# A change to a kernel

A Trainium2 kernel in raw Bass. Each change is traced through the code before it is run; then its result is given, and at the end why.

## The inputs

From the reference program:

~~~python
D_MODEL = 1024
BATCH = 1
SEQ = 256
DEPTH = 2
GRID_W = 64
CTX_LEN = 256
BLOCK = 128
ROPE_BASE = 10000.0
EPS = 1e-6
NEG_INF = -1e30
DA_HEADS = 4
DA_DIM = 32
DA_VDIM = 2 * DA_DIM
HY_WIDTH = 256
HY_SHORT = 3
HY_BANDS = 16
HY_EMB = 1 + 2 * HY_BANDS
HY_FF = 64
HY_SHIFT = 0.05
HY_FAST_DECAY = 0.3
HY_SLOW_DECAY = 1.5
HY_TARGET = 1e-2
WA_HEADS = 4
WA_KV_HEADS = 2
WA_GROUP = WA_HEADS // WA_KV_HEADS
WA_DIM = 64
WINDOW = 128
CF_WIDTH = 256
CF_TAPS = 31
N_BRANCH = 4
BRANCH_W = 256
N_GROUPS = 4
EXP_PER_GROUP = 4
N_EXPERTS = N_GROUPS * EXP_PER_GROUP
TOP_K = 2
D_EXPERT = 512
MOE_BLOCK = 256
OFF_A = 0
W_A = 4 * DA_HEADS * DA_DIM + DA_HEADS * DA_VDIM
OFF_B = OFF_A + W_A
W_B = 3 * HY_WIDTH
OFF_C = OFF_B + W_B
W_C = (WA_HEADS + 2 * WA_KV_HEADS) * WA_DIM
OFF_D = OFF_C + W_C
W_D = 2 * CF_WIDTH
OFF_G = OFF_D + W_D
D_IN = OFF_G + N_BRANCH * D_MODEL
kernel_name = 'hybrid_diffusion_trunk'
~~~

The reference program's inputs, by name, type and shape:

~~~text
x: float32 [1, 256, 1024]
c: float32 [1, 1024]
ctx: float32 [1, 256, 1024]
c_ctx: float32 [1024]
w_mod: float32 [2, 1024, 6144]
b_mod: float32 [2, 6144]
norm1_g: float32 [2, 1024]
norm2_g: float32 [2, 1024]
w_in: float32 [2, 1024, 6656]
b_gate: float32 [2, 4096]
da_qn: float32 [2, 32]
da_kn: float32 [2, 32]
da_lam: float32 [2, 4, 32]
da_subln: float32 [2, 64]
hy_conv_w: float32 [2, 3, 768]
hy_conv_b: float32 [2, 768]
hf_w1: float32 [2, 33, 64]
hf_b1: float32 [2, 64]
hf_w2: float32 [2, 64, 64]
hf_b2: float32 [2, 64]
hf_w3: float32 [2, 64, 64]
hf_b3: float32 [2, 64]
hf_w4: float32 [2, 64, 512]
hf_freq: float32 [2, 64]
hy_bias: float32 [2, 256]
wa_qn: float32 [2, 64]
wa_kn: float32 [2, 64]
wa_sink: float32 [2, 4]
cf_dw_w: float32 [2, 31, 256]
cf_dw_b: float32 [2, 256]
cf_ln_g: float32 [2, 256]
cf_ln_b: float32 [2, 256]
w_branch: float32 [2, 4, 256, 1024]
w_out: float32 [2, 1024, 1024]
w_rg: float32 [2, 1024, 4]
b_rg: float32 [2, 4]
w_re: float32 [2, 1024, 16]
b_re: float32 [2, 16]
w1: float32 [2, 16, 1024, 512]
w3: float32 [2, 16, 1024, 512]
w2: float32 [2, 16, 512, 1024]
~~~

## The kernel

This version passes the check below. Parts that the changes do not touch are left out, as marked.

~~~python
import math
from contextlib import ExitStack
import concourse.bass as bass
from concourse import mybir
import numpy as np
ALU = mybir.AluOpType
ACT = mybir.ActivationFunctionType
AX = mybir.AxisListType
F32 = mybir.dt.float32
I32 = mybir.dt.int32
U32 = mybir.dt.uint32
P = 128
D = 1024
KD = D // P
DEPTH = 2
SEQ = 256
TILES = 4
EPS = 1e-6
NEG = -1e30
NE = 16
PAIRS = NE // 2
HALF = P // 2
SIDE = HALF // 2
FE = 512
# ... lines 25 to 27 left out
BANKS = 8
# ... lines 29 to 37 left out
NR = 344
# ... lines 39 to 44 left out
def constants():
# ... lines 46 to 92 left out
    rank = np.tile(np.arange(4, 0, -1.0), (P, 1))
    before = (i[:, None] < i[None]) / 256.0
    expert = np.tile(np.arange(NE, dtype=f), (P, 1))
# ... lines 96 to 102 stand in the diff
    at, off = {}, 0
    for n, a in parts.items():
        at[n] = (off, a.shape[1])
        off += a.shape[1]
    return np.concatenate(list(parts.values()), 1).astype(np.float32), at
# ... lines 108 to 110 left out
def live(l):
    return TILES if l < DEPTH - 1 else 2
def with_side(l):
    return live(l) == TILES
def room(l):
    return HALF + (SIDE if with_side(l) else 0)
def more_blocks(l):
    return -(-(live(l) * P - room(l)) // P)
SIDE_AT = P * PAIRS
MORE_AT = SIDE_AT + HALF * PAIRS
MORE_MAX = max(more_blocks(l) for l in range(DEPTH)) * NE * P
# ... lines 122 to 151 left out
    out = [("S", ("sq", l, n, t)) for t in tiles]
    out += [("V", ("rstd", l, n, tiles[0], tiles[-1] + 1))]
    out += [("S" if t % 2 else "V", ("xn", l, n, t)) for t in tiles]
    return out
def normed_with(l, n, t):
    last = live(l) - 1
# ... lines 158 to 163 left out
def layer_order(l):
    tt = live(l)
# ... lines 166 to 169 left out
        first = [mod_steps(l, [c]) for c in range(4)]
# ... lines 171 to 239 left out
        steps = mod_steps(l + 1, [c])
# ... lines 241 to 249 left out
        for hf in range(2):
# ... lines 251 to 261 left out
    for t in range(tt):
        for hf in range(2):
            o += [("T", ("hb", l, t, hf)), ("S", ("hbout", l, t, hf))]
        o += [("S", ("hstore", l, t))]
    o += [("T", ("rank", l)), ("V", ("slots", l)), ("T", ("list", l)), ("V", ("list", l))]
# ... lines 267 to 279 stand in the diff
    kind, l, rest = name[0], name[1], name[2:]
    if kind == "mod":
        return [("wmod", l, rest[0])]
    if kind in ("zD", "zAq", "zAk", "zC"):
# ... lines 284 to 295 left out
ORDER = [("S", ("silu", 0))] + [s for l in range(DEPTH) for s in layer_order(l)]
# ... lines 297 to 299 left out
    last = {c: n for n in STEPS["T"] for c in chunks_of(n)}
    chunks = list(dict.fromkeys(c for n in STEPS["T"] for c in chunks_of(n)))
    first = {}
# ... lines 303 to 305 left out
    held, places, before = [None] * RING, [], []
# ... lines 307 to 315 left out
CHUNKS, PLACE, BEFORE = plan_ring()
CHUNK_AT = {name: i for i, (name, _) in enumerate(CHUNKS)}
def loads_before(i):
    return sum(PAIRS if CHUNKS[j][0][0] in ("w1", "w3", "w2") else 1
               for j in range(i) if PLACE[j] == PLACE[i])
def readers(name):
    kind, l, rest = name[0], name[1], name[2:]
    one = {"mod": ("S", "modrow"), "modT": ("V", "modcol"),
           "zB": ("S", "zBout"), "hf": ("V", "hfarg"), "hf4": ("V", "hfwin"), "fnorm": ("V", "fnorms"),
           "fdft": ("S", "fdftout"), "lnmean": ("V", "xc"), "lnvar": ("V", "lnv"), "vxT": ("S", "vxTout"),
           "dft": ("S", "dftout"), "idft": ("V", "hyout"), "gate": ("S", "gtanh"), "br": ("V", "gmul"),
           "zAq": ("S", "zAqout"), "zAk": ("S", "zAkout"), "zC": ("S", "zCout"),
# ... lines 328 to 334 stand in the diff
    if kind == "modB":
# ... lines 336 to 342 left out
    if kind in ("sA", "sC"):
# ... lines 344 to 350 left out
    at = {s: i for i, s in enumerate(ORDER)}
# ... lines 352 to 355 left out
def build_trunk(nc, xin, ccol, const, cols, rows, hfw, wr, wmod, win, wbr, wout, w1, w3, w2, out):
    with ExitStack() as ctx:
        def sb(name, shape, dt=F32):
            return ctx.enter_context(nc.sbuf_tensor(name, shape, dt))
        def sem(name):
            return ctx.enter_context(nc.semaphore(name))
# ... lines 362 to 371 left out
        yT = sb("yT", [P, 2, 2, 512])
# ... lines 373 to 405 left out
        def part(t, at, *shape):
            size = int(np.prod(shape))
            ap = t[:, at:at + size]
            if len(shape) == 2:
                return ap.rearrange("p (a b) -> p a b", a=shape[0])
            if len(shape) == 3:
                return ap.rearrange("p (a b c) -> p a b c", a=shape[0], b=shape[1])
            return ap
# ... lines 414 to 421 left out
        hf = part(m, 4096, 2, 512)
# ... lines 423 to 430 left out
        gbc = part(m, 0, 2, D)
# ... lines 432 to 434 left out
        uT = part(m, 4608, 4, P)
        eth = part(m, 5120, FE)
        es = part(m, 5632, FE)
        ysb = part(m, 6144, D)
# ... lines 439 to 441 left out
        pick = part(m, 7552, 2, TILES * NE)
        both = part(m, 7952, TILES + 2, NE)
# ... lines 444 to 448 left out
        pw = part(m, 7872, 2, TILES)
        slotf = part(m, 7896, 4, TILES)
        idx = part(m, 7912, 4 * TILES).bitcast(U32)
        tok = part(m, 7928, TILES).bitcast(U32)
        lst = part(m, 7932, NE).bitcast(U32)
        at_rank = part(m, 4096, 2 * TILES, P + HALF)
        token_of = part(m, 5632, 2, TILES * NE)
        idx1 = part(m, 7948, 1).bitcast(U32)
# ... lines 457 to 462 stand in the diff
        sqd = part(n_, 3192, 2, 512)
# ... lines 464 to 466 left out
        diag = part(n_, 2048, 2 * TILES, P)
        yn = part(n_, 4096, 256)
        ynq = part(n_, 4352, 256)
        zero = sb("zero", [P, (MORE_AT + MORE_MAX) // P])
        y2 = hT[:, :, :].rearrange("p k n -> p (k n)").rearrange("p (t d) -> p t d", t=4)
        xn = wide[:, :].rearrange("p (t d) -> p t d", t=4)
        acc = wide[:, :].rearrange("p (k n) -> p k n", k=KD)
        ps = ctx.enter_context(nc.psum_tensor("ps", [P, BANKS, 512], F32))
# ... lines 475 to 480 stand in the diff
        ident = c("ident")
# ... lines 482 to 489 left out
        def bank(name):
            return ps[:, bank_of(name), :]
        tensor_done, vector_done, scalar_done, pool_done = (
            sem("tensor_done"), sem("vector_done"), sem("scalar_done"), sem("pool_done"))
# ... lines 494 to 504 left out
        list_cleared = sem("list_cleared")
        h2_stored = sem("h2_stored")
        list_scattered = [sem(f"list_scattered{l}") for l in range(DEPTH)]
        waited = sem("waited")
# ... lines 509 to 521 left out
        uT_ready = sem("uT_ready")
        down_low = sem("down_low")
        down_high = sem("down_high")
# ... lines 525 to 530 stand in the diff
        side_gate_done = sem("side_gate_done")
        side_gate_part = sem("side_gate_part")
# ... lines 533 to 547 left out
        more_index = [sem(f"more_index{l}") for l in range(DEPTH)]
        more_gathered = [sem(f"more_gathered{l}") for l in range(DEPTH)]
        more_tensor = [sem(f"more_tensor{l}") for l in range(DEPTH)]
# ... lines 551 to 556 stand in the diff
        def vector(*name):
            return COUNT["V"][name]
# ... lines 559 to 571 left out
        def assignments(eng, l):
            eng.wait_ge(vector_done, vector("rows", l))
# ... lines 574 to 582 left out
        def _(sp):
# ... lines 584 to 592 left out
            for i, (name, _) in enumerate(CHUNKS):
# ... lines 594 to 602 left out
                if name[0] in experts_weights:
# ... lines 604 to 607 left out
                    if name[0] == "w1":
                        sp.wait_ge(tensor_done, tensor("yC", l, live(l) - 1))
# ... lines 610 to 612 left out
                    sp.wait_ge(tensor_done, tensor("hb", l, live(l) - 1, 1))
                    sp.dma_start(odd_at["w3"], w3[l, 1]).then_inc(odd_landed["w3"], 16)
                    sp.wait_ge(h2_stored, 16 * (live(l) + l * live(0)))
                    sp.dma_start(odd_at["w2"], w2[l, 1]).then_inc(odd_landed["w2"], 16)
                    at = {w: (chunk((w, l)), chunk_landed[PLACE[CHUNK_AT[(w, l)]]])
# ... lines 618 to 620 left out
                    with sp.Fori(1, PAIRS) as e:
                        for w in ("w1", "w3", "w2"):
                            sp.wait_ge(last_reader(w, l), base + e)
                            sp.dma_start(at[w][0], pairs_of[w][l, e, 0]).then_inc(at[w][1], 16)
                            sp.dma_start(odd_at[w], pairs_of[w][l, e, 1]).then_inc(odd_landed[w], 16)
                    count = assignments(sp, l)
                    with sp.If(count > room(l)):
                        sp.wait_ge(last_reader("w2", l), base + PAIRS)
                        with sp.Fori(0, more_blocks(l)) as b:
                            with sp.Fori(0, NE) as e:
                                sp.dma_start(at["w1"][0], w1[l, e]).then_inc(more_landed[l], 16)
# ... lines 632 to 641 stand in the diff
                    sp.wait_ge(y_gathered[live(0) - 1], 32)
                src = source[name[0]][name[1], name[2]]
# ... lines 644 to 658 left out
        def _(pe):
# ... lines 660 to 666 left out
            for n, name in enumerate(STEPS["T"]):
# ... lines 668 to 930 left out
                elif kind == "rank":
                    pe.wait_ge(vector_done, vector("picks", l))
                    T = live(l)
                    pe.matmul(b[:, 0:(T + 1) * NE], c("mean"), both[:, 0:T + 1, :], start=True, stop=False,
                              skip_group_check=True)
                    for q in range(2, T + 1):
                        pe.matmul(b[:, q * NE:(T + 1) * NE], c("mean"), both[:, 1:T + 2 - q, :], start=False, stop=False,
                                  skip_group_check=True)
                    last = pe.matmul(b[:, 0:(T + 1) * NE], c("before"), both[:, 1:T + 2, :], start=False, stop=True,
                                     skip_group_check=True)
                    last.then_inc(tensor_done, 1)
                elif kind == "list":
                    pe.wait_ge(vector_done, vector("slots", l))
                    choices = [(q, t) for q in range(2) for t in range(live(l))]
                    for i, (q, t) in enumerate(choices):
# ... lines 946 to 951 stand in the diff
                    for i, (q, t) in enumerate(choices):
                        last = pe.matmul(b[0:HALF, 0:NE], at_rank[:, q * TILES + t, P:P + HALF],
                                         token_of[:, q, t * NE:(t + 1) * NE],
                                         start=(i == 0), stop=(i == len(choices) - 1))
                    last.then_inc(tensor_done, 1)
                elif kind == "experts":
# ... lines 958 to 960 left out
                    base = l * PAIRS
# ... lines 962 to 967 stand in the diff
                        pe.wait_ge(place[w], first[w] + e * 16)
# ... lines 969 to 978 left out
                    def both_halves(bnk, left, even, odd, cols_, n_k):
                        for k in range(n_k):
                            pe.matmul(ps[0:HALF, bnk, :], left[:, k, 0:HALF], even[:, k, cols_],
                                      start=(k == 0), stop=(k == n_k - 1), skip_group_check=True)
                            last = pe.matmul(ps[HALF:P, bnk, :], left[:, k, HALF:P], odd[:, k, cols_],
                                             start=(k == 0), stop=(k == n_k - 1), skip_group_check=True)
                        return last
                    def four_quarters(bnk, left, quarters):
                        for k in range(4):
                            for g, (weights, k0, rows_, cols_) in enumerate(quarters):
                                last = pe.matmul(ps[SIDE * g:SIDE * (g + 1), bnk, :], left[:, k0 + k, rows_:rows_ + SIDE],
                                                 weights[:, k0 + k, cols_], start=(k == 0), stop=(k == 3),
                                                 skip_group_check=True)
                        return last
# ... lines 993 to 998 stand in the diff
                        if behind_first(l, e):
# ... lines 1000 to 1005 stand in the diff
                            pe.wait_ge(side_xT_ready, e + 1)
                            if behind_first(l, e):
# ... lines 1008 to 1013 stand in the diff
                                pe.wait_ge(y_high, base + e)
                            four_quarters(6, side_xT, split_k(wu, wu2)).then_inc(side_up_done, 1)
# ... lines 1016 to 1022 stand in the diff
                        for f in range(4):
                            last = pe.transpose(ps[:, 2, f * HALF:(f + 1) * HALF], side_u[:, f * P:(f + 1) * P],
                                                ident[0:HALF, 0:HALF])
                        last.then_inc(side_u_turned, 1)
                    def down(e, more):
                        pe.wait_ge(uT_ready, base + e + 1)
# ... lines 1029 to 1040 stand in the diff
                                pe.wait_ge(side_xT_ready, e + 2)
                            low, high = slice(0, FE), slice(FE, D)
                            four_quarters(7, side_uT, [(wd, 0, 0, low), (wd2, 0, SIDE, low), (wd, 0, 0, high),
                                                       (wd2, 0, SIDE, high)]).then_inc(side_down_done, 1)
                    def pair(e, more):
                        gate_and_up(e)
                        if more:
                            pe.wait_ge(tokens_gathered, e * 16 + 16 * (base + 2))
                            turn_tokens()
                        turn_u(e)
                        if side and more:
                            pe.wait_ge(side_gathered, e * 16 + 32)
                            pe.wait_ge(side_gate_sum, e + 1)
                            turn_side()
                        down(e, more)
                    pe.wait_ge(tokens_gathered, 16 * (base + 1))
                    turn_tokens()
                    if side:
                        pe.wait_ge(side_gathered, 16)
# ... lines 1060 to 1069 stand in the diff
                            pe.wait_ge(more_gathered[l], n_block * 16 + 16)
                            for k in range(KD):
                                last = pe.transpose(ps[:, k // 4, (k % 4) * P:(k % 4 + 1) * P], xg[:, k * P:(k + 1) * P], ident)
                            last.then_inc(more_tensor[l], 1)
                            pe.wait_ge(more_vector[l], n_block * 4 + 1)
                            pe.wait_ge(more_landed[l], n_block * 48 + 48)
                            for w, bnk in ((wg, 2), (wu, 3)):
                                for k in range(KD):
                                    last = pe.matmul(ps[:, bnk, :], xgT[:, k, :], w[:, k, :], start=(k == 0), stop=(k == KD - 1))
# ... lines 1079 to 1092 stand in the diff
                    raise KeyError(kind)
        @block.scalar
        def _(act):
            act.wait_ge(cond_landed, 16)
            for n, name in enumerate(STEPS["S"]):
# ... lines 1098 to 1289 left out
                elif kind == "hstore":
# ... lines 1291 to 1294 left out
                    act.dma_start(h2_dram[t * P:(t + 1) * P, :], xn[:, t, :]).then_inc(h2_stored, 16)
                    act.nop().then_inc(scalar_done, 1)
                elif kind == "experts":
# ... lines 1298 to 1307 left out
                    def tanh(e):
# ... lines 1309 to 1311 left out
                        act.activation(eth, ps[:, 2, :], ACT.Tanh, scale=0.5).then_inc(tanh_ready, 1)
                    def side_parts(e):
# ... lines 1314 to 1316 left out
                        act.activation(side_part, ps[HALF:P, 7, :], ACT.Copy).then_inc(side_gate_part, 1)
                        act.wait_ge(side_gate_sum, e + 1)
                        act.activation(side_act, side_gate, ACT.Tanh, scale=0.5).then_inc(side_tanh, 1)
                        act.wait_ge(side_up_done, e + 1)
# ... lines 1321 to 1329 stand in the diff
                        act.wait_ge(y_high, base + e + 1)
                        act.wait_ge(y_low, base + e + 1)
                        act.dma_start(rows_of[e], ysb).then_inc(y_stored, 16)
                        if side:
                            act.wait_ge(side_y_ready, e + 1)
                            act.dma_start(side_rows_of[e, :, 0:FE], side_y[0:HALF, :]).then_inc(side_y_stored, 16)
                            act.dma_start(side_rows_of[e, :, FE:D], side_y[HALF:P, :]).then_inc(side_y_stored, 16)
                    def pair(e, more):
                        tanh(e)
                        if side:
                            side_parts(e)
                        if more:
                            turned(e + 1)
                        turned_u(e)
                        result(e)
                    turned(0)
                    pair(0, True)
# ... lines 1347 to 1357 stand in the diff
                    raise KeyError(kind)
        @block.gpsimd
        def _(gp):
# ... lines 1361 to 1366 stand in the diff
                if n:
# ... lines 1368 to 1390 left out
                elif kind == "experts":
# ... lines 1392 to 1394 left out
                    gp.wait_ge(h2_stored, 16 * (tt + l * live(0)))
                    gp.wait_ge(vector_done, vector("list", l))
                    for e in range(PAIRS):
                        if e:
                            gp.wait_ge(tokens_turned, base + e)
                        gp.indirect_dma_start(out=xg, out_offset=None, in_=h2_dram,
                                              in_offset=bass.IndirectOffsetOnAxis(ap=lst[:, e:e + 1], axis=0))\
# ... lines 1402 to 1406 left out
                        else:
                            gp.wait_ge(vector_done, vector("sidelist", l))
                        gp.indirect_dma_start(out=side_x, out_offset=None, in_=h2_dram,
# ... lines 1410 to 1418 stand in the diff
                        gp.wait_ge(tensor_done, tensor("experts", l))
                        for t in range(tt):
                            for q, dst in enumerate((xn, y2)):
                                at = (2 + q) * TILES + t
                                gp.indirect_dma_start(out=dst[:, t, :], out_offset=None, in_=y_dram[0:rows_, :],
                                                      in_offset=bass.IndirectOffsetOnAxis(ap=idx[:, at:at + 1], axis=0))\
                                  .then_inc(y_gathered[t], 16)
# ... lines 1426 to 1458 stand in the diff
        @block.vector
        def _(v):
            links = [0]
            def link(ins):
                links[0] += 1
                ins.then_inc(vector_chain, 1)
                v.wait_ge(vector_chain, links[0])
# ... lines 1466 to 1519 left out
            for n, name in enumerate(STEPS["V"]):
# ... lines 1521 to 1527 left out
                        v.wait_ge(tensor_done, tensor("experts", l - 1))
# ... lines 1529 to 1633 left out
                    v.wait_ge(tensor_done, tensor("hf", l, i))
                    a, kk = hfarg[0:64, :], hfk[0:64, :]
                    link(v.tensor_scalar(a, bank(("hf", l, i))[0:64, 0:256], col[0:64, l, C_HF + i - 1:C_HF + i],
                                         col[0:64, l, C_HF + 3:C_HF + 4], ALU.add, ALU.mult))
# ... lines 1638 to 1868 left out
                elif kind == "list":
                    v.wait_ge(tensor_done, tensor("list", l))
                    of = bank(("list", l))[:, 0:NE].rearrange("p (e two) -> p two e", two=2)
                    v.tensor_copy(lst[0:HALF, 0:PAIRS], of[0:HALF, 0])
# ... lines 1873 to 1878 stand in the diff
                    v.tensor_copy(lst[0:SIDE, PAIRS:NE], of[0:SIDE, 0])
                    last = v.tensor_copy(lst[SIDE:HALF, PAIRS:NE], of[SIDE:HALF, 1])
                    last.then_inc(vector_done, 1)
                elif kind == "weights1":
# ... lines 1883 to 1888 left out
                elif kind == "weights2":
                    v.wait_ge(scalar_done, scalar("rexp", l))
# ... lines 1891 to 1925 left out
                elif kind == "experts":
                    base = l * PAIRS
                    side = with_side(l)
                    def turned(e):
# ... lines 1930 to 1932 left out
                        v.tensor_copy(xgT[:, 0:4, :], ps[:, 0, :].rearrange("p (k n) -> p k n", n=P)).then_inc(turned_low, 1)
                    def side_turned_out(e):
# ... lines 1935 to 1937 left out
                        v.tensor_copy(side_xT, ps[:, 7, :].rearrange("p (k n) -> p k n", n=HALF)).then_inc(side_xT_ready, 1)
# ... lines 1939 to 1942 left out
                    def side_activated(e):
                        v.wait_ge(side_gate_part, e + 1)
                        v.tensor_tensor(side_gate, ps[0:HALF, 7, :], side_part, ALU.add).then_inc(side_gate_sum, 1)
# ... lines 1946 to 1948 left out
                    def hidden(e):
                        v.wait_ge(gate_ready, base + e + 1)
                        v.wait_ge(up_done, base + e + 1)
                        v.tensor_tensor(u, es, ps[:, 3, :], ALU.mult).then_inc(u_ready, 1)
                    def side_hidden(e):
                        v.wait_ge(side_up_copied, e + 1)
                        v.tensor_tensor(side_part, ps[0:HALF, 6, :], side_up_part, ALU.add).then_inc(side_up_sum, 1)
                        v.wait_ge(side_up_sum, e + 1)
                        v.wait_ge(side_act_ready, e + 1)
# ... lines 1958 to 1966 stand in the diff
                         .then_inc(side_uT_ready, 1)
                        v.wait_ge(side_down_done, e + 1)
                        if behind_first(l, e):
                            v.wait_ge(side_y_stored, e * 32)
                        v.tensor_copy(side_y, ps[:, 7, :]).then_inc(side_y_ready, 1)
                    def pair(e, more):
                        activated(e)
                        if side:
                            side_activated(e)
                        hidden(e)
                        if side:
                            side_hidden(e)
                        if more:
# ... lines 1980 to 1985 stand in the diff
                    turned(0)
# ... lines 1987 to 2009 stand in the diff
                    for q in range(2):
                        for t in range(tt):
                            last = v.tensor_scalar(diag[:, q * TILES + t, :], ident, pw[:, q, t:t + 1], None, ALU.mult)
# ... lines 2013 to 2021 stand in the diff
                    last = v.tensor_tensor(x[:, t, :], x[:, t, :], xn[:, t, :], ALU.add)
# ... lines 2023 to 2030 left out
    I = {k: _np.asarray(v) for k, v in inputs.items()}
# ... lines 2032 to 2046 left out
    rows = _np.zeros((DEPTH, NR), _np.float32)
# ... lines 2048 to 2085 left out
        wb, wc, wd, wg = w[:, 768:1536], w[:, 1536:2048], w[:, 2048:2560], w[:, 2560:]
# ... lines 2087 to 2115 left out
~~~

## The check

Each version is built for the chip and then run in the instruction-level simulator with its race detector on. The run must end, and the outputs must be finite and agree with the reference within bounds. A version can fail by a data race, a semaphore race, a deadlock, NaN or inf, wrong values, a read of memory that it has not written, or a refusal by the build. The simulator fills memory that was never written with NaN and refuses most reads of bytes that still belong to an earlier tile.

## Change 1, to the kernel above

~~~diff
--- before.py
+++ after.py
@@ -96,7 +96,7 @@
     token = i[:, None] + P * np.arange(TILES)[None]
     heads = np.zeros((P, 2))
     heads[0:64, 0] = heads[64:P, 1] = 1 / 64
-    slot = np.tile(np.arange(HALF + SIDE, dtype=f), (P, 1))
+    slot = np.tile(np.arange(P, dtype=f), (P, 1))
     parts = dict(ident=np.eye(P), feat=featT, win=tiles(win2), mean=np.full((P, P), 1 / 256), dft=tiles(dft),
                  idft=tiles(idft), mask=mask.reshape(P, -1),
                  cosa=ca, sina=sa, cosc=cc, sinc=sc, rank=rank, before=before, expert=expert, token=token, slot=slot, heads=heads)
@@ -267,13 +267,17 @@
     if with_side(l):
         o += [("V", ("sideslots", l)), ("T", ("sidelist", l)), ("V", ("sidelist", l))]
     o += gate_steps(l, (10, 11))
-    o += [("V", ("weights1", l)), ("S", ("rexp", l)), ("V", ("weights2", l)), ("V", ("rows", l))]
+    o += [("V", ("weights1", l)), ("S", ("rexp", l)), ("V", ("weights2", l))]
+    if not with_side(l):
+        o += [("V", ("weighted", l)), ("T", ("rowweight", l)), ("V", ("rowweight", l))]
+    o += [("V", ("rows", l))]
     o += [("T", ("experts", l)), ("S", ("experts", l)), ("V", ("experts", l)), ("P", ("experts", l))]
     o += [s for c in (4, 5) for s in mod_steps(l + 1, [c])] if l + 1 < DEPTH else []
-    o += [("V", ("diag", l))]
+    o += [("V", ("diag", l))] if with_side(l) else []
     for t in range(tt):
         for hf in range(2):
-            o += [("T", ("mix", l, t, hf)), ("V", ("mixgate", l, t, hf))]
+            o += [("T", ("mix", l, t, hf))] if with_side(l) else []
+            o += [("V", ("mixgate", l, t, hf))]
         o += [("V", ("xup2", l, t))]
     return o
 def chunks_of(name):
@@ -328,7 +332,7 @@
            "qkTA": ("S", "qkToutA"), "qkTC": ("S", "qkToutC"), "pTA": ("S", "pToutA"), "pTC": ("S", "pToutC"),
            "yM": ("V", "yrA"), "yR": ("V", "ynA"), "yC": ("S", "yToutC"),
            "wo": ("V", "xup"), "lg": ("S", "lgrow"), "lgT": ("V", "lgout"), "hb": ("S", "hbout"), "rank": ("V", "list"),
-           "mix": ("V", "mixgate"), "list": ("V", "list"), "sidelist": ("V", "sidelist")}
+           "mix": ("V", "mixgate"), "list": ("V", "list"), "sidelist": ("V", "sidelist"), "rowweight": ("V", "rowweight")}
     if kind in one:
         e, k = one[kind]
         return [(e, (k, l, *rest))]
@@ -457,6 +461,13 @@
         most = part(m, 7949, 1)
         flag = part(m, 7950, 1).bitcast(I32)
         both_picked = part(m, 8060, 2, TILES * NE)
+        weight_of = part(m, 5760, 2, TILES * NE)
+        row_token = part(m, 7680, 2, PAIRS)
+        row_weight = part(m, 7696, PAIRS)
+        block_weights = part(m, 7704, NE)
+        block_weight = part(m, 7720, 1)
+        block_token = part(m, 7721, 3)
+        mixing = yT[:, 0, 0, 0:2 * P].rearrange("p (t n) -> p t n", t=2)
         ud = part(n_, 0, 2, 2, 286)
         cv = part(n_, 1144, 2, 512)
         thd = part(n_, 2168, 2, 512)
@@ -475,6 +486,7 @@
         h2_dram = nc.dram_tensor("h2_scratch", (TILES * P, D), F32, kind="Internal").ap()
         y_dram = nc.dram_tensor("y_scratch", (MORE_AT + MORE_MAX, D), F32, kind="Internal").ap()
         list_dram = nc.dram_tensor("list_scratch", (MORE_AT + MORE_MAX, 1), U32, kind="Internal").ap()
+        weight_dram = nc.dram_tensor("weight_scratch", (MORE_AT + MORE_MAX, 1), F32, kind="Internal").ap()
         def c(name, cols_=None):
             at, n = CONST_AT[name]
             return con[:, at:at + n]
@@ -525,6 +537,8 @@
         y_low = sem("y_low")
         y_high = sem("y_high")
         y_stored = sem("y_stored")
+        mixing_ready = sem("mixing_ready")
+        y_mixed = sem("y_mixed")
         side_gathered = sem("side_gathered")
         side_turned = sem("side_turned")
         side_xT_ready = sem("side_xT_ready")
@@ -551,6 +565,7 @@
         more_vector = [sem(f"more_vector{l}") for l in range(DEPTH)]
         more_scalar = [sem(f"more_scalar{l}") for l in range(DEPTH)]
         more_stored = [sem(f"more_stored{l}") for l in range(DEPTH)]
+        more_weights = sem("more_weights")
         done_of = {"T": tensor_done, "V": vector_done, "S": scalar_done, "P": pool_done}
         def tensor(*name):
             return COUNT["T"][name]
@@ -632,10 +647,11 @@
                                 sp.dma_start(at["w3"][0], w3[l, e]).then_inc(more_landed[l], 16)
                                 sp.dma_start(at["w2"][0], w2[l, e]).then_inc(more_landed[l], 16)
                                 sp.wait_ge(more_vector[l], b * (4 * NE) + e * 4 + 4)
-                                rows_at = y_dram[MORE_AT:MORE_AT + more_blocks(l) * NE * P, :].rearrange(
-                                    "(b e p) d -> b e p d", e=NE, p=P)
-                                sp.dma_start(rows_at[b, e], ysb).then_inc(more_stored[l], 16)
-                                sp.wait_ge(more_stored[l], b * (16 * NE) + e * 16 + 16)
+                                if with_side(l):
+                                    rows_at = y_dram[MORE_AT:MORE_AT + more_blocks(l) * NE * P, :].rearrange(
+                                        "(b e p) d -> b e p d", e=NE, p=P)
+                                    sp.dma_start(rows_at[b, e], ysb).then_inc(more_stored[l], 16)
+                                    sp.wait_ge(more_stored[l], b * (16 * NE) + e * 16 + 16)
                                 sp.sem_inc(waited, 1)
                     continue
                 if name == ("win", 1, 0):
@@ -946,6 +962,13 @@
                         last = pe.matmul(b[:, 0:NE], at_rank[:, q * TILES + t, 0:P], token_of[:, q, t * NE:(t + 1) * NE],
                                          start=(i == 0), stop=(i == len(choices) - 1))
                     last.then_inc(tensor_done, 1)
+                elif kind == "rowweight":
+                    pe.wait_ge(vector_done, vector("weighted", l))
+                    choices = [(q, t) for q in range(2) for t in range(live(l))]
+                    for i, (q, t) in enumerate(choices):
+                        last = pe.matmul(b[:, 0:NE], at_rank[:, q * TILES + t, 0:P], weight_of[:, q, t * NE:(t + 1) * NE],
+                                         start=(i == 0), stop=(i == len(choices) - 1))
+                    last.then_inc(tensor_done, 1)
                 elif kind == "sidelist":
                     pe.wait_ge(vector_done, vector("sideslots", l))
                     choices = [(q, t) for q in range(2) for t in range(live(l))]
@@ -962,6 +985,7 @@
                     side = with_side(l)
                     wg, wu, wd = chunk3(("w1", l)), chunk3(("w3", l)), chunk3(("w2", l), 4)
                     wg2, wu2, wd2 = odd3("w1"), odd3("w3"), odd3("w2", 4)
+                    u_bank, low_bank, high_bank = (4, 5, 6) if side else (2, 2, 3)
                     place = {w: chunk_landed[PLACE[CHUNK_AT[(w, l)]]] for w in ("w1", "w3", "w2")}
                     first = {w: landed((w, l)) for w in ("w1", "w3", "w2")}
                     def weights_landed(w, e):
@@ -993,6 +1017,18 @@
                     def split_k(even, odd):
                         whole = slice(0, FE)
                         return [(even, 0, 0, whole), (odd, 0, SIDE, whole), (even, 4, 0, whole), (odd, 4, SIDE, whole)]
+                    def mix_block(first, last_):
+                        for t in range(live(l)):
+                            for half in range(2):
+                                last = pe.matmul(ps[:, 4 + 2 * t + half, :], mixing[:, t, :],
+                                                 ysb[:, half * 512:(half + 1) * 512], start=first, stop=last_,
+                                                 skip_group_check=True)
+                        return last
+                    def mix(e):
+                        pe.wait_ge(mixing_ready, e + 1)
+                        pe.wait_ge(y_low, base + e + 1)
+                        pe.wait_ge(y_high, base + e + 1)
+                        mix_block(e == 0, e == PAIRS - 1).then_inc(y_mixed, 1)
                     def gate_and_up(e):
                         pe.wait_ge(turned_low, base + e + 1)
                         pe.wait_ge(turned_high, base + e + 1)
@@ -1000,6 +1036,8 @@
                             pe.wait_ge(u_ready, base + e)
                             if side:
                                 pe.wait_ge(side_uT_ready, e)
+                            if not side:
+                                pe.wait_ge(y_low, base + e)
                         weights_landed("w1", e)
                         both_halves(2, xgT, wg, wg2, slice(0, FE), KD).then_inc(gate_done, 1)
                         if side:
@@ -1008,6 +1046,10 @@
                                 pe.wait_ge(side_y_ready, e)
                             four_quarters(7, side_xT, split_k(wg, wg2)).then_inc(side_gate_done, 1)
                         weights_landed("w3", e)
+                        if not side:
+                            if e:
+                                mix(e - 1)
+                            pe.wait_ge(y_high, base + e)
                         both_halves(3, xgT, wu, wu2, slice(0, FE), KD).then_inc(up_done, 1)
                         if side:
                             if behind_first(l, e):
@@ -1016,7 +1058,7 @@
                     def turn_u(e):
                         pe.wait_ge(u_ready, base + e + 1)
                         for f in range(4):
-                            last = pe.transpose(ps[:, 4, f * P:(f + 1) * P], u[:, f * P:(f + 1) * P], ident)
+                            last = pe.transpose(ps[:, u_bank, f * P:(f + 1) * P], u[:, f * P:(f + 1) * P], ident)
                         last.then_inc(u_turned, 1)
                     def turn_side_u(e):
                         pe.wait_ge(side_u_ready, e + 1)
@@ -1029,12 +1071,12 @@
                         weights_landed("w2", e)
                         if behind_first(l, e):
                             pe.wait_ge(y_low, base + e)
-                        both_halves(5, uT, wd, wd2, slice(0, FE), 4).then_inc(down_low, 1)
+                        both_halves(low_bank, uT, wd, wd2, slice(0, FE), 4).then_inc(down_low, 1)
                         if side:
                             turn_side_u(e)
                         if behind_first(l, e):
                             pe.wait_ge(y_high, base + e)
-                        both_halves(6, uT, wd, wd2, slice(FE, D), 4).then_inc(down_high, 1)
+                        both_halves(high_bank, uT, wd, wd2, slice(FE, D), 4).then_inc(down_high, 1)
                         if side:
                             pe.wait_ge(side_uT_ready, e + 1)
                             if more:
@@ -1060,10 +1102,12 @@
                         turn_side()
                     for e in range(PAIRS):
                         pair(e, e < PAIRS - 1)
-                    pe.wait_ge(y_low, base + PAIRS)
-                    pe.wait_ge(y_high, base + PAIRS)
                     if side:
+                        pe.wait_ge(y_low, base + PAIRS)
+                        pe.wait_ge(y_high, base + PAIRS)
                         pe.wait_ge(side_y_ready, PAIRS)
+                    else:
+                        mix(PAIRS - 1)
                     count = assignments(pe, l)
                     with pe.If(count > room(l)):
                         with pe.Fori(0, more_blocks(l) * NE) as n_block:
@@ -1079,14 +1123,17 @@
                             last.then_inc(more_tensor[l], 1)
                             pe.wait_ge(more_vector[l], n_block * 4 + 2)
                             for f in range(4):
-                                last = pe.transpose(ps[:, 4, f * P:(f + 1) * P], u[:, f * P:(f + 1) * P], ident)
+                                last = pe.transpose(ps[:, u_bank, f * P:(f + 1) * P], u[:, f * P:(f + 1) * P], ident)
                             last.then_inc(more_tensor[l], 1)
                             pe.wait_ge(more_vector[l], n_block * 4 + 3)
                             for half in range(2):
                                 for f in range(4):
-                                    last = pe.matmul(ps[:, 5 + half, :], uT[:, f, :], wd[:, f, half * 512:(half + 1) * 512],
+                                    last = pe.matmul(ps[:, low_bank + half, :], uT[:, f, :], wd[:, f, half * 512:(half + 1) * 512],
                                                      start=(f == 0), stop=(f == 3))
                             last.then_inc(more_tensor[l], 1)
+                            if not side:
+                                pe.wait_ge(more_vector[l], n_block * 4 + 4)
+                                mix_block(False, True).then_inc(more_tensor[l], 1)
                         pe.wait_ge(more_vector[l], more_blocks(l) * NE * 4)
                     pe.nop().then_inc(tensor_done, 1)
                 else:
@@ -1321,9 +1368,16 @@
                         act.activation(side_up_part, ps[HALF:P, 6, :], ACT.Copy).then_inc(side_up_copied, 1)
                     def turned_u(e):
                         act.wait_ge(u_turned, base + e + 1)
-                        act.activation(uT, ps[:, 4, :].rearrange("p (f n) -> p f n", n=P), ACT.Copy).then_inc(uT_ready, 1)
+                        act.activation(uT, ps[:, 4 if side else 2, :].rearrange("p (f n) -> p f n", n=P), ACT.Copy)\
+                           .then_inc(uT_ready, 1)
                     def result(e):
                         act.wait_ge(down_high, base + e + 1)
+                        if not side:
+                            act.wait_ge(y_stored, base * 16)
+                            if not isinstance(e, int) or e:
+                                act.wait_ge(y_mixed, e)
+                            act.activation(ysb[:, 512:D], ps[:, 3, :], ACT.Copy).then_inc(y_high, 1)
+                            return
                         if behind_first(l, e):
                             act.wait_ge(y_stored, (base + e) * 16)
                         act.activation(ysb[:, 512:D], ps[:, 6, :], ACT.Copy).then_inc(y_high, 1)
@@ -1347,11 +1401,12 @@
                     with act.Fori(1, PAIRS - 1) as e:
                         pair(e, True)
                     pair(PAIRS - 1, False)
-                    act.wait_ge(y_stored, (base + PAIRS) * 16)
+                    if side:
+                        act.wait_ge(y_stored, (base + PAIRS) * 16)
                     count = assignments(act, l)
                     with act.If(count > room(l)):
                         with act.Fori(0, more_blocks(l) * NE) as n_block:
-                            act.wait_ge(more_tensor[l], n_block * 4 + 2)
+                            act.wait_ge(more_tensor[l], n_block * (4 if side else 5) + 2)
                             act.activation(eth, ps[:, 2, :], ACT.Tanh, scale=0.5).then_inc(more_scalar[l], 1)
                     act.nop().then_inc(scalar_done, 1)
                 else:
@@ -1361,6 +1416,7 @@
             gm = [s for s in STEPS["V"] if s[0] == "gmul"]
             gp.wait_ge(vector_done, vector("pads", 0))
             gp.dma_start(list_dram.rearrange("(p n) o -> p (n o)", p=P), zero[:].bitcast(U32)).then_inc(list_cleared, 16)
+            gp.dma_start(weight_dram.rearrange("(p n) o -> p (n o)", p=P), zero[:]).then_inc(list_cleared, 16)
             for n, name in enumerate(STEPS["P"]):
                 kind, l, rest = name[0], name[1], name[2:]
                 W = 128 * live(l)
@@ -1410,9 +1466,9 @@
                                               in_offset=bass.IndirectOffsetOnAxis(
                                                   ap=lst[0:HALF, PAIRS + e:PAIRS + e + 1], axis=0))\
                           .then_inc(side_gathered, 16)
-                    gp.wait_ge(y_stored, 16 * (base + PAIRS))
                     gp.wait_ge(tokens_turned, base + PAIRS)
                     if side:
+                        gp.wait_ge(y_stored, 16 * (base + PAIRS))
                         gp.wait_ge(side_y_stored, 32 * PAIRS)
                     def gather_y(rows_):
                         gp.wait_ge(scalar_done, scalar("experts", l))
@@ -1426,33 +1482,47 @@
                     count = assignments(gp, l)
                     more = more_blocks(l)
                     with gp.If(count > room(l)):
-                        gp.wait_ge(list_cleared, 16)
+                        gp.wait_ge(list_cleared, 32)
                         for q in range(2):
                             for t in range(tt):
                                 gp.indirect_dma_start(
                                     out=list_dram,
                                     out_offset=bass.IndirectOffsetOnAxis(ap=idx[:, q * TILES + t:q * TILES + t + 1], axis=0),
                                     in_=tok[:, t:t + 1], in_offset=None).then_inc(list_scattered[l], 16)
-                        gp.wait_ge(list_scattered[l], 16 * 2 * tt)
-                        entries = list_dram[MORE_AT:MORE_AT + more * P * NE, :].rearrange(
-                            "(b p e) o -> b p (e o)", p=P, e=NE)
+                                if not side:
+                                    gp.indirect_dma_start(
+                                        out=weight_dram,
+                                        out_offset=bass.IndirectOffsetOnAxis(ap=idx[:, q * TILES + t:q * TILES + t + 1], axis=0),
+                                        in_=pw[:, q, t:t + 1], in_offset=None).then_inc(list_scattered[l], 16)
+                        gp.wait_ge(list_scattered[l], 16 * 2 * tt * (1 if side else 2))
+                        entries, entry_weights = (of[MORE_AT:MORE_AT + more * P * NE, :].rearrange(
+                            "(b p e) o -> b p (e o)", p=P, e=NE) for of in (list_dram, weight_dram))
+                        copies = 1 if side else 3
                         with gp.Fori(0, more) as b:
                             gp.dma_start(lst, entries[b]).then_inc(more_list[l], 16)
                             gp.wait_ge(more_list[l], b * 16 + 16)
+                            if not side:
+                                gp.dma_start(block_weights, entry_weights[b]).then_inc(more_weights, 16)
+                                gp.wait_ge(more_weights, b * 16 + 16)
                             gp.sem_inc(waited, 1)
                             with gp.Fori(0, NE) as e:
+                                if not side:
+                                    gp.tensor_copy(block_token[:, 0:1], lst[:, bass.ds(e, 1)]).then_inc(more_index[l], 1)
+                                    gp.tensor_copy(block_weight, block_weights[:, bass.ds(e, 1)]).then_inc(more_index[l], 1)
                                 gp.tensor_copy(idx1, lst[:, bass.ds(e, 1)]).then_inc(more_index[l], 1)
-                                gp.wait_ge(more_index[l], b * NE + e + 1)
+                                gp.wait_ge(more_index[l], b * (copies * NE) + e * copies + copies)
                                 gp.sem_inc(waited, 1)
                                 gp.indirect_dma_start(out=xg, out_offset=None, in_=h2_dram,
                                                       in_offset=bass.IndirectOffsetOnAxis(ap=idx1[:, 0:1], axis=0))\
                                   .then_inc(more_gathered[l], 16)
                                 gp.wait_ge(more_vector[l], b * (4 * NE) + e * 4 + 1)
                                 gp.sem_inc(waited, 1)
-                        gp.wait_ge(more_stored[l], 16 * NE * more)
-                        gather_y(MORE_AT + more * NE * P)
-                    with gp.Else():
-                        gather_y(MORE_AT if side else SIDE_AT)
+                        if side:
+                            gp.wait_ge(more_stored[l], 16 * NE * more)
+                            gather_y(MORE_AT + more * NE * P)
+                    if side:
+                        with gp.Else():
+                            gather_y(MORE_AT)
                     gp.nop().then_inc(pool_done, 1)
                 else:
                     raise KeyError(kind)
@@ -1873,6 +1943,20 @@
                     link(v.tensor_copy(lst[HALF:P, 0:PAIRS], of[HALF:P, 1]))
                     last = v.tensor_reduce(most, bank(("rank", l))[:, tt * NE:(tt + 1) * NE], AX.X, ALU.max)
                     last.then_inc(vector_done, 1)
+                elif kind == "weighted":
+                    pk = pick[:, :, 0:tt * NE].rearrange("p q (t e) -> p q t e", e=NE)
+                    for q in range(2):
+                        last = v.tensor_tensor(weight_of[:, q, 0:tt * NE].rearrange("p (t e) -> p t e", e=NE), pk[:, q],
+                                               pw[:, q, 0:tt].unsqueeze(2).broadcast_to([P, tt, NE]), ALU.mult)
+                    last.then_inc(vector_done, 1)
+                elif kind == "rowweight":
+                    v.wait_ge(tensor_done, tensor("rowweight", l))
+                    of = bank(("rowweight", l))[:, 0:NE].rearrange("p (e two) -> p two e", two=2)
+                    v.tensor_copy(row_weight[0:HALF, :], of[0:HALF, 0])
+                    v.tensor_copy(row_weight[HALF:P, :], of[HALF:P, 1])
+                    link(v.tensor_copy(row_token[:, 0, :], lst[:, 0:PAIRS]))
+                    last = v.tensor_scalar(row_token[:, 1, :], row_token[:, 0, :], float(P), None, ALU.subtract)
+                    last.then_inc(vector_done, 1)
                 elif kind == "sidelist":
                     v.wait_ge(tensor_done, tensor("sidelist", l))
                     of = bank(("sidelist", l))[:, 0:NE].rearrange("p (e two) -> p two e", two=2)
@@ -1958,9 +2042,22 @@
                         v.tensor_tensor(side_u, side_act, side_part, ALU.mult).then_inc(side_u_ready, 1)
                     def result(e):
                         v.wait_ge(down_low, base + e + 1)
+                        if not side:
+                            v.wait_ge(y_stored, base * 16)
+                            if e:
+                                v.wait_ge(y_mixed, e)
+                            v.tensor_copy(ysb[:, 0:512], ps[:, 2, :]).then_inc(y_low, 1)
+                            return
                         if behind_first(l, e):
                             v.wait_ge(y_stored, (base + e) * 16)
                         v.tensor_copy(ysb[:, 0:512], ps[:, 5, :]).then_inc(y_low, 1)
+                    def mixing_of(e):
+                        if e:
+                            v.wait_ge(y_mixed, e)
+                        for t in range(2):
+                            last = v.tensor_scalar(mixing[:, t, :], c("slot"), row_token[:, t, e:e + 1],
+                                                   row_weight[:, e:e + 1], ALU.is_equal, ALU.mult)
+                        last.then_inc(mixing_ready, 1)
                     def side_result(e):
                         v.wait_ge(side_u_turned, e + 1)
                         v.tensor_copy(side_uT, ps[:, 2, 0:4 * HALF].rearrange("p (f n) -> p f n", n=HALF))\
@@ -1980,6 +2077,8 @@
                             turned(e + 1)
                         if side and more:
                             side_turned_out(e + 1)
+                        if not side:
+                            mixing_of(e)
                         result(e)
                         if side:
                             side_result(e)
@@ -1987,23 +2086,40 @@
                     if side:
                         side_turned_out(0)
                     pair(0, True)
-                    with v.Fori(1, PAIRS - 1) as e:
-                        pair(e, True)
+                    if side:
+                        with v.Fori(1, PAIRS - 1) as e:
+                            pair(e, True)
+                    else:
+                        for e in range(1, PAIRS - 1):
+                            pair(e, True)
                     pair(PAIRS - 1, False)
                     count = assignments(v, l)
+                    steps = 4 if side else 5
                     with v.If(count > room(l)):
-                        v.wait_ge(y_stored, 16 * (base + PAIRS))
+                        if side:
+                            v.wait_ge(y_stored, 16 * (base + PAIRS))
+                        else:
+                            v.wait_ge(y_mixed, PAIRS)
                         with v.Fori(0, more_blocks(l) * NE) as n_block:
-                            v.wait_ge(more_tensor[l], n_block * 4 + 1)
+                            v.wait_ge(more_tensor[l], n_block * steps + 1)
+                            if not side:
+                                v.wait_ge(more_index[l], n_block * 3 + 3)
+                                v.tensor_scalar(block_token[:, 1:2], block_token[:, 0:1], float(P), None, ALU.subtract)
+                                v.drain()
+                                for t in range(2):
+                                    v.tensor_scalar(mixing[:, t, :], c("slot"), block_token[:, t:t + 1], block_weight,
+                                                    ALU.is_equal, ALU.mult)
                             v.tensor_copy(xgT, ps[:, 0:2, :].rearrange("p a (k n) -> p (a k) n", n=P)).then_inc(more_vector[l], 1)
                             v.wait_ge(more_scalar[l], n_block + 1)
                             v.scalar_tensor_tensor(out=es, in0=eth, scalar=1.0, in1=ps[:, 2, :], op0=ALU.add, op1=ALU.mult)
                             v.drain()
                             v.tensor_tensor(u, es, ps[:, 3, :], ALU.mult).then_inc(more_vector[l], 1)
-                            v.wait_ge(more_tensor[l], n_block * 4 + 3)
-                            v.tensor_copy(uT, ps[:, 4, :].rearrange("p (f n) -> p f n", n=P)).then_inc(more_vector[l], 1)
-                            v.wait_ge(more_tensor[l], n_block * 4 + 4)
-                            v.tensor_copy(ysb.rearrange("p (a n) -> p a n", a=2), ps[:, 5:7, :]).then_inc(more_vector[l], 1)
+                            v.wait_ge(more_tensor[l], n_block * steps + 3)
+                            v.tensor_copy(uT, ps[:, 4 if side else 2, :].rearrange("p (f n) -> p f n", n=P))\
+                             .then_inc(more_vector[l], 1)
+                            v.wait_ge(more_tensor[l], n_block * steps + 4)
+                            results = ps[:, 5:7, :] if side else ps[:, 2:4, :]
+                            v.tensor_copy(ysb.rearrange("p (a n) -> p a n", a=2), results).then_inc(more_vector[l], 1)
                     v.nop().then_inc(vector_done, 1)
                 elif kind == "diag":
                     v.wait_ge(tensor_done, tensor("experts", l))
@@ -2013,9 +2129,14 @@
                     last.then_inc(vector_done, 1)
                 elif kind == "mixgate":
                     t, half = rest
-                    v.wait_ge(tensor_done, tensor("mix", l, t, half))
+                    if with_side(l):
+                        v.wait_ge(tensor_done, tensor("mix", l, t, half))
+                        mixed = bank(("mix", l, t, half))
+                    else:
+                        v.wait_ge(tensor_done, tensor("experts", l))
+                        mixed = ps[:, 4 + 2 * t + half, :]
                     at = slice(half * 512, half * 512 + 512)
-                    last = v.tensor_tensor(xn[:, t, at], bank(("mix", l, t, half)), gbc[:, t // 2, at], ALU.mult)
+                    last = v.tensor_tensor(xn[:, t, at], mixed, gbc[:, t // 2, at], ALU.mult)
                     last.then_inc(vector_done, 1)
                 elif kind == "xup2":
                     (t,) = rest
~~~

### Trace

1. Hunks in order.
- `slot` grows from 96 to 128 columns.
- Layer 1 (`not with_side`) gains the steps `weighted`, `rowweight` (V, T, V) and loses `diag` and `mix`. `readers` gains `rowweight`.
- New views on `m`: `weight_of` 5760, `row_token` 7680, `row_weight` 7696, `block_weights` 7704, `block_weight` 7720, `block_token` 7721. `mixing` lies on `yT`.
- New `weight_dram` and semaphores `mixing_ready`, `y_mixed`, `more_weights`.
- SP stores overflow rows only with side.
- PE: `rowweight` matmuls; u and down results go to banks 2, 2, 3; `mix_block` accumulates in banks 4 to 7; the final y waits become side-only; the overflow loop has five increments.
- ACT: bank 2 for `turned_u`, bank 3 for `result`, and the final `y_stored` wait is side-only.
- Pool: second clearing DMA, weight scatter, three copies per block, no `gather_y` in layer 1.
- V: the two new steps, `mixing_of`, an unrolled layer 1 loop, overflow mixing, and `mixgate` reading `ps[:, 4 + 2 * t + half, :]`.

2. Do the new views collide? `token_of` is 5632..5760 and `weight_of` 5760..5888. `pick` ends at 7680; the new small views run 7680..7724. Views on the left-out lines 444 to 448 cannot be compared. `weight_of` is inside `es`, and `at_rank` (4096..5632) covers `uT` and `eth`. Those are written in `experts`, after PE's `rowweight` in the queue and behind PE increments such as `gate_done`. The printed overlaps close. The users of `c("slot")` in `slots` are left out, so its widening is not settled there.

3. Are the weights the right ones? `weighted` multiplies `pick` by `pw`; `rowweight` uses the same `at_rank[..., 0:P]` as `list`, then takes even experts in rows 0..63 and odd in 64..127, as `lst` does. `row_token[:, 0, :]` converts U32 to F32, and after `link` the second copy subtracts 128. Token 200 gives 200 and 72, so it hits column 72 of t=1 only. An empty row has weight 0. Both pointer scalars of `mixing_of` are F32, which the Trainium skill's Vector page requires of two pointer scalars in one instruction. Values close.

4. PE loop of layer 1, base 8.
- e=0: gate waits for `y_low` 8, met by layer 0; up waits for `y_high` 8. `turn_u` overwrites bank 2 after `u_ready` 9, which follows the tanh and V reads. Down-low overwrites bank 2 after `uT_ready` 9; down-high overwrites bank 3, whose read also precedes `u_ready` 9.
- V: `mixing_of(0)` gives `mixing_ready` 1, `result(0)` gives `y_low` 9. ACT gives `y_high` 9.
- e=1: gate waits for `y_low` 9, then `mix(0)` waits for 1, 9, 9 and increments `y_mixed` to 1; up waits for `y_high` 9.
- e=4: V's `mixing_of(4)` waits for `y_mixed` 4, given by `mix(3)` in PE's `gate_and_up(4)`, which needs only results of pair 3. No cycle.
- e=7: after the loop, `mix(7)` waits for 8, 16, 16 and increments `y_mixed` to 8.

5. Is `y_stored` still consistent? Layer 0 adds 8 × 16 = 128 and layer 1 waits for `base * 16` = 128 without storing. This closes. ACT's Fori value takes the branch `not isinstance(e, int) or e`, so `y_mixed` is awaited there too.

6. Is accumulation in banks 4 to 7 disturbed? `mix_block(e == 0, e == PAIRS - 1)` starts each bank once. Between mixes PE writes banks 0 to 3 only. By the Trainium skill's PSUM page `first_mm` clears only its own bank, and `last_mm` has no effect, so the overflow's `mix_block(False, True)` still adds. Closed. Earlier readers of these banks on V and ACT precede `y_low` 9 and `y_high` 9 in queue order.

7. Overflow, layer 1: two blocks of 16, n from 0 to 31. PE increments are 5n+1 to 5n+5; V waits for 5n+1, 5n+3, 5n+4; ACT for 5n+2. At n=0 these are 1, 3, 4 and 2; at n=17, 86, 88, 89 and 87; at n=31, 156, 158, 159 and 157. Pool gives three `more_index` per block: b=1, e=1 needs 48+3+3=54, and V's 17×3+3 is 54. Pool overwrites `block_token` only after `more_vector` 4n+1, behind V's mixing operations. V rewrites `mixing` after PE's next transpose, which follows the earlier mix in PE order. The clearing wait of 32 needs both DMAs. Stale layer 0 tokens in `list_dram` meet zero weights, since only layer 1 scatters to `weight_dram`. Counts close.

8. What do the removed gathers leave waiting? The printed consumer `sp.wait_ge(y_gathered[live(0) - 1], 32)` is met by layer 0, and `mix` with its operands is gone in layer 1. `xn` is now written by V; its h2 store was awaited through `h2_stored`, then token gathers, PE and V. Closed.

9. Who orders V's read of banks 4 to 7 behind `mix(7)`? The reader has `v.wait_ge(tensor_done, tensor("experts", l))`, then reads `mixed = ps[:, 4 + 2 * t + half, :]`. The increment is `pe.nop().then_inc(tensor_done, 1)`. Before the change, PE stood at `pe.wait_ge(y_low, base + PAIRS)` and `y_high`, so the last expert results had been copied out before the nop. Now those waits are under `if side:` and the other branch is `mix(PAIRS - 1)` alone.

10. Does anything between supply completion? `assignments(pe, l)` shows a wait on V's `rows`, long past. With the If not taken, the nop comes next. Its wait for `more_vector`, if taken, counts V's fourth step, which precedes the last `mix_block`. The PSUM page of the Trainium skill says a nop after a matmul is not a completion signal, because the sequencer waits only for dispatch. The increment that does signal completion, `y_mixed` 8, is awaited by V only inside `v.If(count > room(l))`; the fifth `more_tensor` increment of n=31 is awaited by nobody.

11. Could V be late enough anyway? V's last work is `result(7)`, which gives `y_low` 16, the very event that releases `mix(7)`. V then needs only the branch and `tensor_done`. The eight products of 512 columns to banks 4 to 7 are still ahead, and V's first `mixgate` reads bank 4. Delay is not an order, so this access is unordered on both branches.

12. Ranking: the printed arithmetic, counts and bank reuse in the loop hold. The fault met first is the read of banks 4 to 7 behind a nop-attached increment, a matmul write against a Vector read of one bank. The remaining doubt is whether the simulator treats `nop` as queued behind the matmuls, and the left-out users of `slot` and of `m`. The forecast is a data race, with a fair chance that the nop is taken as ordered and the version passes.

Verdict before the run: it fails with a data race (chance of passing: 42 in 100).

### Result

The version failed with a data race.

~~~text
PsumBankConflict: PSUM bank conflict (core 0): DVE READ(ps) and the earlier PE WRITE(ps) both use PSUM bank 4, partitions 0-31, and nothing orders them: the earlier instruction is PE instruction #3677 and engine DVE is only synchronized with PE instructions through #3676.
Prior Instruction I-5683 :  PE Matmult wait:S[y_high]>=16 out=[dt.float32@ps_set+2048:[[4096, 128], [1, 512]]] in=[dt.float32@m_set+6144:[[9736, 128], [1, 512]], dt.float32@yT_set:[[2048, 128], [1, 128]]] start_tensor_calc=False stop_tensor_calc=True tile_size=(128, 128) tile_position=(0, 0) 
Current Instruction I-11220 : DVE TensorTensor wait:S[tensor_done]>=506 out=[dt.float32@wide_set:[[4096, 128], [1, 512]]] in=[dt.float32@ps_set+2048:[[4096, 128], [1, 512]], dt.float32@m_set:[[9736, 128], [1, 512]]] op=AluOpType.mult  update:S[vector_done]++1
~~~

## Trying a fix

Steps 9 to 11 found it: the DVE TensorTensor I-11220, waiting `tensor_done` >= 506, reads bank 4 while PE #3677, I-5683 of `mix(7)`, is unordered. PE must await `y_mixed` 8 before its nop, and the overflow's 160th `more_tensor` too, so every `tensor_done` waiter benefits.

~~~diff
--- before.py
+++ after.py
@@ -1109,4 +1109,5 @@
                     else:
                         mix(PAIRS - 1)
+                        pe.wait_ge(y_mixed, PAIRS)
                     count = assignments(pe, l)
                     with pe.If(count > room(l)):
@@ -1136,4 +1137,6 @@
                                 mix_block(False, True).then_inc(more_tensor[l], 1)
                         pe.wait_ge(more_vector[l], more_blocks(l) * NE * 4)
+                        if not side:
+                            pe.wait_ge(more_tensor[l], more_blocks(l) * NE * 5)
                     pe.nop().then_inc(tensor_done, 1)
                 else:
~~~

`mix(7)` brings `y_mixed` to 8 on its last matmul, so the nop now follows completion of all eight products; the overflow count is 2 × 16 × 5 = 160, all raised by PE before the wait. Neither wait depends on a later event, so no deadlock arises. The remaining risk is a later fault hidden so far, in `mixgate`'s write of `xn` or in the values, and that the detector gives a wait on an engine's own increment less weight. Chance of passing: 85 in 100.

The patched version passed the check.

The run bears out the wait for `y_mixed` 8, which orders `mixgate` behind the products of `mix(7)`; the patched version was not run on a chip. The forecast's "all eight products" is false: with `live(1)` = 2 and two halves, `mix_block` issues four. The patch cures the fault on the plain path, and makes PE wait for the end of `mix(7)` before it reaches the overflow branch too. The message comes from the plain path, since V's overflow branch waits for `y_mixed` 8 itself. The overflow wait of 160 rests on the code: it was not tested alone, and nothing printed shows that the check takes that branch in layer 1.

## Why change 1 failed

The rule that step 10 cites decides the case: a nop's increment can fire while a matmul is in flight, whereas one attached to the matmul fires on completion. Before the change PE waited for `y_low` and `y_high` ahead of the nop, and `mixgate` waited on its own `mix` step. A chip could meet a bank collision or stale sums here.

The trace in hindsight. Steps 9 and 10 decided it. Step 11 is false twice. "The eight products of 512 columns": `mix_block` issues four in layer 1, one for each of banks 4 to 7. `y_low` 16 as "the very event that releases `mix(7)`": `mixing_ready` 8 and `y_high` 16 are needed too. Step 3 overstates the Vector page, which asks that two pointer scalars share a dtype, not that they be F32; its conclusion stands. The result settles step 12's doubt: the checker does not count the nop as completing the matmuls. Step 2 left the unseen views and `slot` users open; the patched version passes without touching them.

To carry over. When a change puts new matmuls just before a nop that signals another engine, check on each branch that the signal or the reader comes after the last matmul's completion, for example through a wait, direct or by way of a consumer, on an increment attached to that matmul, or through a drain that carries the signal.
